# A change to a kernel

A Trainium2 kernel in Tile. Each change is traced through the code before it is run; then its result is given, and at the end why.

## The inputs

From the reference program:

~~~python
D_MODEL = 2048
BATCH = 1
SEQ = 128
DEPTH = 1
DEC_BATCH = 1
DEC_SEQ = 512
PAST_LEN = 128
GRID_W = 64
N_HEADS = 8
QK_NOPE_DIM = 128
ROPE_DIM = 64
V_DIM = 128
KV_RANK = 256
ATTN_W = N_HEADS * V_DIM
CONV_W = D_MODEL - ATTN_W
CONV_K = 3
Q_COLS = N_HEADS * (QK_NOPE_DIM + ROPE_DIM)
IN_COLS = Q_COLS + KV_RANK + ROPE_DIM + 3 * CONV_W
D_FF = -(-8 * D_MODEL // (3 * 256)) * 256
Q_BLOCK = 128
ROPE_THETA = 10000.0
EPS = 1e-6
kernel_name = "hybrid_mla_shortconv_diffusion_step"
_drawn_inputs = setup_inputs
def setup_inputs(seed: int = 0) -> dict:
    key = jax.random.key(seed)
    ks = jax.random.split(key, 24)
    f32 = jnp.float32
    def nrm(k, shape, s=1.0):
        return jax.random.normal(k, shape, f32) * s
    def gain(k, shape):
        return 1.0 + 0.05 * jax.random.normal(k, shape, f32)
    return {
        'x_prompt': nrm(ks[0], (BATCH, SEQ, D_MODEL)),
        'x_sample': nrm(ks[1], (DEC_BATCH, DEC_SEQ, D_MODEL)),
        'cache_ckv': nrm(ks[2], (DEC_BATCH, DEPTH, PAST_LEN, KV_RANK)),
        'cache_krope': nrm(ks[3], (DEC_BATCH, DEPTH, PAST_LEN, ROPE_DIM)),
        'c': nrm(ks[4], (DEC_BATCH, D_MODEL)),
        'c_ctx': nrm(ks[5], (D_MODEL,)),
        'w_ada': nrm(ks[6], (DEPTH, D_MODEL, 6 * D_MODEL), 0.5 * D_MODEL ** -0.5),
        'b_ada': nrm(ks[7], (DEPTH, 6 * D_MODEL), 0.02),
        'g_norm1': gain(ks[8], (DEPTH, D_MODEL)),
        'w_in': nrm(ks[9], (DEPTH, D_MODEL, IN_COLS), D_MODEL ** -0.5),
        'g_kv': gain(ks[10], (DEPTH, KV_RANK)),
        'w_uk': nrm(ks[11], (DEPTH, KV_RANK, N_HEADS, QK_NOPE_DIM), KV_RANK ** -0.5),
        'w_uv': nrm(ks[12], (DEPTH, KV_RANK, N_HEADS, V_DIM), KV_RANK ** -0.5),
        'w_conv': nrm(ks[13], (DEPTH, CONV_K, CONV_W), CONV_K ** -0.5),
        'g_attn_out': gain(ks[14], (DEPTH, ATTN_W)),
        'g_conv_out': gain(ks[15], (DEPTH, CONV_W)),
        'w_out': nrm(ks[16], (DEPTH, D_MODEL, D_MODEL), D_MODEL ** -0.5),
        'g_norm2': gain(ks[17], (DEPTH, D_MODEL)),
        'w_gate_up': nrm(ks[18], (DEPTH, D_MODEL, 2 * D_FF), D_MODEL ** -0.5),
        'w_down': nrm(ks[19], (DEPTH, D_FF, D_MODEL), D_FF ** -0.5),
        'g_final': gain(ks[20], (D_MODEL,)),
    }
def setup_inputs(seed=0):
    import zlib
    import numpy as np
    out = dict(_drawn_inputs(seed))
    spreads = {}
    factors = {'cache_krope': 3.351, 'g_attn_out': 5.654, 'g_conv_out': 5.62, 'g_norm2': 4.099}
    for name, (base, spread) in spreads.items():
        noise = np.random.default_rng([zlib.crc32(name.encode()), seed]).standard_normal(out[name].shape)
        drawn = base * np.exp(spread * noise) if base else spread * noise
        out[name] = __import__('jax').numpy.asarray(drawn.astype(out[name].dtype))
    for name, factor in factors.items():
        out[name] = (out[name] * factor).astype(out[name].dtype)
    return out
~~~

## The kernel

This version passes the check below.

~~~python
from contextlib import ExitStack
import numpy as np
import concourse.bacc as bacc
import concourse.bass as bass
import concourse.tile as tile
from concourse import mybir
from concourse.bass_utils import run_bass_kernel_spmd
F32 = mybir.dt.float32
F32R = mybir.dt.float32r
AF = mybir.ActivationFunctionType
ALU = mybir.AluOpType
AX = mybir.AxisListType
P = 128
D = 2048
KT = D // P
NH = 8
NOPE = 128
ROPE = 64
KVR = 256
CW = 1024
DFF = 5632
NMID = DFF // P
CHUNK = 4
NU = KT // 4
ND_U = (NMID - CHUNK) // 4
WINDOW = KT // 2
JOINS = (0, 1, 2, 3, 8, 9, 10, 11, 16, 17)
S = 512
C = 128
QK = NOPE + ROPE
SCALE = QK ** -0.5
EPS = 1e-6
GRID_W = 64
NR = 57
FIRST = dict(acc=2, aw=2, wr=3, wh=3, wl=3, T1=4, T2=3)
SECOND = dict(wr=3, ws=1, hl=3, T1=4, T2=3)
NEARLY = 8
GROUPS = [(0,), (1,)] + [(k, k + 1) for k in range(2, KT, 2)]
RATES = (0.82, 1.1, 0.83)
PRODUCTS = (("p1", 0, "b11", 322), ("p2", 1, "b21", 322), ("p6", 5, "t2", 322), ("p7", 3, "t3", 322),
            ("p4", 2, "t4", 322), ("p5", 4, "n1", 320), ("p3", 6, "b22", 320))
LAG = 1
_OFF = {}
def _columns(*names):
    n = 0
    for name, w in names:
        _OFF[name] = (n, n + w)
        n += w
    return n
NFIRST = _columns(("bada1", 2 * 32), ("g1", 2 * KT), ("gkv", 2), ("ctx", 2 * P), ("ctxkr", P), ("sel", 4))
NCONST = _columns(("bada2", 2 * 64), ("g2", 2 * KT), ("gattn", 8), ("gconv", 8), ("gfin", KT), ("wconv", 24), ("ident", P))
def build(nc, a):
    with tile.TileContext(nc, schedule_with_timeline_sim=True) as tc, ExitStack() as es:
        pool = es.enter_context(tc.tile_pool(name="sb", bufs=1))
        dram = es.enter_context(tc.tile_pool(name="dr", bufs=1, space=bass.MemoryType.DRAM))
        _emit(nc, tc, pool, dram, a)
def _emit(nc, tc, pool, dram, a):
    V, A, T, G = nc.vector, nc.scalar, nc.tensor, nc.gpsimd
    brief_pools, psums = ExitStack(), ExitStack()
    bpool, bufs = brief_pools.enter_context(tc.tile_pool(name="first", bufs=1, reuse_waits="tile")), FIRST
    psum = psums.enter_context(tc.tile_pool(name="ps", bufs=1, space=bass.MemoryType.PSUM, reuse_waits="tile"))
    def R(dtype=F32, shape=(P, 2, 320), name="r"):
        return pool.tile(list(shape), dtype, name=name, tag="R", bufs=NR)
    def T1(dtype=F32, shape=(P, 2, 320), name="t1"):
        return bpool.tile(list(shape), dtype, name=name, tag="T1", bufs=bufs["T1"])
    def T2(dtype=F32, shape=(P, 2, 320), name="t2"):
        return bpool.tile(list(shape), dtype, name=name, tag="T2", bufs=bufs["T2"])
    def dr(name, shape):
        return dram.tile(list(shape), F32, name=name, tag=name, bufs=1)
    def tagged(tag, shape, n=None, dtype=F32):
        return bpool.tile(list(shape), dtype, name=tag, tag=tag, bufs=n or bufs[tag])
    def small(shape, name, bufs=2):
        return tagged(name, shape, bufs)
    def psA():
        return psum.tile([P, 2, 512], F32, name="psA", tag="psA", bufs=2)
    def psB():
        return psum.tile([P, 512], F32, name="psB", tag="psB", bufs=4)
    def sam(t):
        return t[:, :, 0:256]
    def pro(t):
        return t[:, :, 256:320]
    def row(t):
        return t[:, :, 0:320]
    def two(ap, n):
        return ap.rearrange("p (j n) -> p j n", j=2)
    PARTS = ((0, sam), (1, pro))
    def last_of(engine):
        return next(i for i in reversed(nc.cur_bb.bb.instructions) if i.engine == engine.engine)
    class after:
        def __init__(self, *ins):
            self.c = [tc.issue_after(i) for i in ins]
        def __enter__(self):
            for c in self.c:
                c.__enter__()
        def __exit__(self, *e):
            for c in self.c:
                c.__exit__(*e)
    def split(hi, lo, src):
        A.copy(hi, src)
        return V.tensor_tensor(lo, src, hi.bitcast(F32), op=ALU.subtract)
    def split_mul(hi, lo, src, s):
        A.mul(hi, src, s)
        V.scalar_tensor_tensor(lo, src, s, hi.bitcast(F32), op0=ALU.mult, op1=ALU.subtract)
    def load(src, shape):
        raw = tagged("wr", shape)
        nc.sync.dma_start(raw, src)
        return raw
    def wsplit(raw):
        hi, lo = tagged("wh", raw.shape, dtype=F32R), tagged("wl", raw.shape, dtype=F32R)
        newest[V] = split(hi, lo, raw).ins
        background(2)
        return hi, lo
    def mm3(out, w, x, first, last, n=320, halves=(0, 1)):
        for i, (p, q) in enumerate(((0, 0), (0, 1), (1, 0))):
            for j in halves:
                newest[T] = T.matmul(out[:, j, 0:n], w[p], x[q][:, j, 0:n], start=first and i == 0, stop=last and i == 2).ins
    def fetch(dst, src):
        with after(newest[nc.sync]):
            newest[nc.sync] = nc.sync.dma_start(dst, src).ins
    newest = {}
    cc = R(F32, (P, KT, 2))
    newest[nc.sync] = nc.sync.dma_start(cc, a["cc"]).ins
    const = pool.tile([P, NCONST], F32, name="const")
    const1 = R(F32, (P, NFIRST))
    def cst(name, *dims):
        lo, hi = _OFF[name]
        ap = (const1 if name in ("bada1", "g1", "gkv", "ctx", "ctxkr", "sel") else const)[:, lo:hi]
        if len(dims) == 2:
            ap = ap.rearrange("p (a b) -> p a b", a=dims[0])
        return ap
    ident = cst("ident")
    bada = cst("bada2", 64, 2)
    ones = pool.tile([P, P], F32, name="ones")
    G.memset(ones, 1.0)
    eps = pool.tile([P, 1], F32, name="eps")
    G.memset(eps, EPS)
    sc = pool.tile([P, KT, 2], F32, name="sc")
    scp = R(F32, (P, KT, 32))
    G.memset(scp, 0.0)
    A.activation(sc, cc, AF.Silu)
    A.copy(scp[:, :, 0:2], sc)
    mod1 = pool.tile([P, KT, 2, 2], F32, name="mod1")
    mod2 = pool.tile([P, 64, 2], F32, name="mod2")
    def rstd(ssq, width, halves=(0, 1), out=None):
        out = out or R()
        v, t = T2(), T1()
        for j in halves:
            ps = psB()[:, 0:320]
            T.matmul(ps, ones, ssq[:, j, :], start=True, stop=True)
            A.activation(t[:, j, :], ps, AF.Ln, bias=eps, scale=1.0 / width)
            V.tensor_scalar(v[:, j, :], ps, 1.0 / width, EPS, op0=ALU.mult, op1=ALU.add)
        hs = slice(halves[0], halves[-1] + 1)
        vv, tt, oo = v[:, hs, :], t[:, hs, :], out[:, hs, :]
        A.activation(oo, tt, AF.Exp, scale=-0.5)
        V.tensor_tensor(tt, oo, oo, op=ALU.mult)
        V.scalar_tensor_tensor(tt, tt, -0.5, vv, op0=ALU.mult, op1=ALU.mult)
        V.scalar_tensor_tensor(oo, tt, 1.5, oo, op0=ALU.add, op1=ALU.mult)
        return out
    def add_sq(acc, t, first, e=G):
        if first:
            A.activation(acc, t, AF.Square)
        else:
            q = T2()
            qv = q if len(t.shape) == 3 else q[:, 0, :]
            A.activation(qv, t, AF.Square)
            e.tensor_tensor(acc, acc, qv, op=ALU.add)
    def ada1(g):
        pb = psB()
        for q in range(4):
            if q % 2:
                ws = [R(F32, (P, 2, 256)) for _ in range(2)]
                for i in range(2):
                    fetch(ws[i], a["ada1"][g, q, :, 2 * i:2 * i + 2])
            else:
                w = tagged("wr", (P, 4, 256))
                fetch(w, a["ada1"][g, q])
                ws = [w[:, 0:2], w[:, 2:4]]
            for i in range(2):
                for j in range(4):
                    T.matmul(pb[32 * j:32 * j + 32, 0:P], scp[:, 4 * q + 2 * i + j // 2, :],
                             ws[i][:, j // 2, (j % 2) * P:(j % 2 + 1) * P], start=q + i == 0, stop=q + i == 4)
        if g == 0:
            fetch(const1, a["const1"])
        ev = T2(F32, (P, 256), "ev")
        A.copy(ev[:, 0:P], pb[:, 0:P])
        T.matmul(pb[:, 256:260], ev[:, 0:P], cst("sel"), start=True, stop=True)
        b = cst("bada1").rearrange("p (s k v) -> p k s v", s=2, v=2)[:, g]
        V.tensor_tensor(mod1[:, g], two(pb[:, 256:260], 2), b, op=ALU.add)
        V.scalar_tensor_tensor(mod1[:, g, 1], mod1[:, g, 1], 1.0, cst("g1", KT, 2)[:, g, :], op0=ALU.add, op1=ALU.mult)
    def ada2(b):
        acc = [tagged("acc", (P, 1024)) for _ in range(2)]
        for k in range(KT):
            w = tagged("aw", (P, 1024))
            nc.sync.dma_start(w, a["ada2"][b, k])
            with after(newest[V]):
                for v in range(2):
                    if k == 0:
                        V.tensor_scalar(acc[v], w, sc[:, k, v:v + 1], None, op0=ALU.mult)
                    else:
                        V.scalar_tensor_tensor(acc[v], w, sc[:, k, v:v + 1], acc[v], op0=ALU.mult, op1=ALU.add)
            yield
        with after(newest[T]):
            pb, pt = psB(), psB()
            for h in range(2):
                for v in range(2):
                    for j in range(4):
                        T.matmul(pb[32 * j:32 * j + 32, (2 * h + v) * P:(2 * h + v + 1) * P], ones[:, 0:32],
                                 acc[v][:, (4 * h + j) * P:(4 * h + j + 1) * P], start=True, stop=True)
            ev = T2(F32, (P, 512), "ev")
            A.copy(ev, pb)
        yield
        with after(newest[T]):
            for c in range(4):
                T.transpose(pt[:, c * P:(c + 1) * P], ev[:, c * P:(c + 1) * P], ident)
            col = pt.rearrange("p (h v j x) -> p h j v x", h=2, v=2, j=4)[:, :, :, :, 0]
            fs = slice(8 * b, 8 * b + 8)
            V.tensor_tensor(mod2[:, fs, :].rearrange("p (h j) v -> p h j v", h=2), col,
                            bada[:, fs, :].rearrange("p (h j) v -> p h j v", h=2), op=ALU.add)
            if 4 <= b < 6:
                g = cst("g2", KT, 2)[:, 8 * (b - 4):8 * (b - 4) + 8, :]
                V.scalar_tensor_tensor(mod2[:, fs, :], mod2[:, fs, :], 1.0, g, op0=ALU.add, op1=ALU.mult)
        yield
        yield
    def ada2_steps():
        for b in (0, 1, 2, 4, 3, 5, 6, 7):
            yield from ada2(b)
    steps = ada2_steps()
    credit = [0.0, 0.0]
    def background(n):
        credit[0] += n * credit[1]
        while credit[0] >= 1:
            credit[0] -= 1
            next(steps, None)
    def rest_of_background():
        for _ in steps:
            pass
    def modulate(xk, sh, sc_):
        hi, lo = R(F32R, (P, 2, 322)), R(F32R, (P, 2, 322))
        for v, f in PARTS:
            split_mul(f(hi), f(lo), f(xk), sc_[:, v:v + 1])
        split(hi[:, :, 320:322], lo[:, :, 320:322], sh.unsqueeze(2).broadcast_to([P, 2, 2]))
        return hi, lo
    def scaled(ps, r, out=None):
        t, c2 = out or T1(), small([P, 2], "c2", 3)
        V.tensor_tensor(t, row(ps), r, op=ALU.mult)
        V.tensor_copy(c2, ps[:, :, 320])
        return t, c2
    def finish(ps, r, out=None):
        t, c2 = scaled(ps, r)
        o = R() if out is None else None
        for v, f in PARTS:
            A.activation(f(o) if out is None else out[v], f(t), AF.Identity, bias=c2[:, v:v + 1])
        return o
    hs = []
    part = [None] * NEARLY
    ssq = R()
    for k in GROUPS[0]:
        ada1(k)
    for gi, ks in enumerate(GROUPS):
        ws = {}
        for k in ks:
            x = T1()
            fetch(x, a["x"][k])
            raw = tagged("wr", (P, NEARLY, P))
            fetch(raw, a["w_early"][k])
            hs.append(modulate(x, mod1[:, k, 0], mod1[:, k, 1]))
            add_sq(ssq, x, k == 0)
            ws[k] = wsplit(raw)
        if gi + 1 < len(GROUPS):
            for k in GROUPS[gi + 1]:
                ada1(k)
        for m in range(NEARLY):
            ps = psA()
            for k in ks:
                mm3(ps, [t[:, m, :] for t in ws[k]], hs[k], k == ks[0], k == ks[-1], 322)
            if gi == 0:
                part[m] = R(F32, (P, 2, 322))
                V.tensor_copy(part[m], ps[:, :, 0:322])
            else:
                V.tensor_tensor(part[m], ps[:, :, 0:322], part[m], op=ALU.add)
    r1 = rstd(ssq, D)
    nc.sync.dma_start(const, a["const"])
    cos, sin = R(F32, (P, 2, 256)), R(F32, (P, 2, 256))
    nc.sync.dma_start(cos, a["rope"][0])
    nc.sync.dma_start(sin, a["rope"][1])
    def rope(p):
        o, t = R(), T2(F32, (P, 2, 256))
        V.tensor_tensor(sam(o), sam(p), cos, op=ALU.mult)
        for q in range(4):
            i, o_ = 32 * q, 32 * (q ^ 1)
            V.tensor_tensor(t[o_:o_ + 32], sam(p)[i:i + 32], sin[i:i + 32], op=ALU.mult)
        V.tensor_tensor(sam(o), sam(o), t, op=ALU.add)
        A.copy(pro(o), pro(p))
        return o
    ckv_h, ckv_l = [R(F32R, (P, 640)) for _ in range(2)], [R(F32R, (P, 640)) for _ in range(2)]
    prompt = R(F32, (P, 4, C))
    ckvp = prompt[:, 0:2, :]
    kr_h, kr_l = R(F32R, (P, 640)), R(F32R, (P, 640))
    krp = [prompt[:, 2 + i, :] for i in range(2)]
    qr, qn = [], []
    def early_ckv():
        ps = [finish(part[i], r1) for i in range(2)]
        q = R()
        add_sq(q, ps[0], True)
        add_sq(q, ps[1], False, V)
        rk = rstd(q, KVR)
        ctx = cst("ctx", 2, P)
        for i in range(2):
            n = T1()
            V.scalar_tensor_tensor(n, ps[i], cst("gkv")[:, i:i + 1], rk, op0=ALU.mult, op1=ALU.mult)
            split(ckv_h[i][:, 0:128], ckv_l[i][:, 0:128], ctx[:, i, :])
            split(two(ckv_h[i][:, 128:640], 256), two(ckv_l[i][:, 128:640], 256), sam(n))
            A.copy(two(ckvp[:, i, :], 64), pro(n))
        nc.scalar.dma_start(a["o_ckv"], ckvp)
    def early_kr():
        ko = rope(finish(part[2], r1))
        split(kr_h[:, 0:128], kr_l[:, 0:128], cst("ctxkr"))
        split(two(kr_h[:, 128:640], 256), two(kr_l[:, 128:640], 256), sam(ko))
        for i in range(2):
            G.memset(krp[i], 0.0)
            A.copy(two(krp[i][64 * i:64 * i + 64, :], 64), pro(ko)[64 * i:64 * i + 64])
        nc.scalar.dma_start(a["o_kr"], krp[0][0:64, :])
    def early_qr():
        qr.append(rope(finish(part[3 + len(qr)], r1)))
    def early_qn():
        qn.append(finish(part[7], r1))
    early = [early_ckv, early_kr, early_qr, early_qr, early_qr, early_qr, early_qn]
    def proj(w, xs, pieces=(0, 1), n=320):
        ps = psA()
        for i in pieces:
            ws = wsplit(load(w[:, 8 * i:8 * i + 8], (P, 8, P)))
            for k in range(8):
                mm3(ps, [t[:, k, :] for t in ws], xs[8 * (i - pieces[0]) + k], k == 0 and i == pieces[0],
                    k == 7 and i == pieces[-1], n)
        return ps
    def seq(t):
        return two(t[:, 0:S], 256), two(t[:, S:640], 64)
    credit[1] = RATES[0]
    wcv = cst("wconv", 8, 3)
    conv = [dr(f"conv{c}", (P, 640)) for c in range(8)]
    cssq = R()
    for c in range(8):
        z, y = T2(F32, (P, 640)), T2(F32, (P, 640))
        finish(proj(a["w_rest"][3 * c], hs, n=322), r1, seq(z))
        t, c2 = scaled(proj(a["w_rest"][3 * c + 1], hs, n=322), r1)
        for v, f in PARTS:
            V.scalar_tensor_tensor(seq(z)[v], f(t), c2[:, v:v + 1], seq(z)[v], op0=ALU.add, op1=ALU.mult)
        A.mul(y, z, wcv[:, c, 1:2])
        for lo, hi in ((0, S), (S, 640)):
            V.scalar_tensor_tensor(y[:, lo + 1:hi], z[:, lo:hi - 1], wcv[:, c, 0:1], y[:, lo + 1:hi],
                                   op0=ALU.mult, op1=ALU.add)
            V.scalar_tensor_tensor(y[:, lo:hi - 1], z[:, lo + 1:hi], wcv[:, c, 2:3], y[:, lo:hi - 1],
                                   op0=ALU.mult, op1=ALU.add)
        t, c2 = scaled(proj(a["w_rest"][3 * c + 2], hs, n=322), r1, R())
        for v, f in PARTS:
            V.scalar_tensor_tensor(f(t), f(t), c2[:, v:v + 1], seq(y)[v], op0=ALU.add, op1=ALU.mult)
        nc.scalar.dma_start(two(conv[c], 320), t)
        if early:
            early.pop(0)()
        add_sq(cssq, t, c == 0)
    credit[1] = RATES[1]
    for h in range(1, NH):
        qn.append(finish(proj(a["w_rest"][23 + h], hs, n=322), r1))
    del hs
    rc = rstd(cssq, CW, out=cssq)
    def kv_pair(pr):
        raw = load(a["w_kv"][pr], (P, 2, 2, 256))
        both = wsplit(raw)
        uk, uv = [t[:, 0] for t in both], [t[:, 1] for t in both]
        pk = R(F32, (P, 5, C))
        def keys(e):
            cs = slice(e * P, (e + 1) * P)
            ps = psA()
            for r in range(2):
                mm3(ps, [t[:, r, cs] for t in uk], (two(ckv_h[r], 320), two(ckv_l[r], 320)), r == 0, r == 1)
            kh, kl = R(F32R), R(F32R)
            split(kh, kl, row(ps))
            pb = psB()
            for r in range(2):
                T.matmul(pb[:, 0:C], raw[:, 0, r, cs], ckvp[:, r, :], start=r == 0, stop=r == 1)
            kp = pk[:, e, :]
            A.copy(kp, pb[:, 0:C])
            return kh, kl, kp
        vh, vl = [R(F32R, (P, 5, P)) for _ in range(2)], [R(F32R, (P, 5, P)) for _ in range(2)]
        for t0 in (0, 2, 4):
            n = min(2, 5 - t0)
            pb = psB()
            pv = pb.rearrange("p (t e d) -> p t e d", t=2, e=2)
            for t in range(t0, t0 + n):
                out = pb[:, (t - t0) * 256:(t - t0 + 1) * 256]
                ts = slice(t * P, (t + 1) * P)
                for r in range(2):
                    T.matmul(out, ckv_h[r][:, ts], uv[0][:, r, :], start=r == 0, stop=False)
                    T.matmul(out, ckv_h[r][:, ts], uv[1][:, r, :], start=False, stop=False)
                    T.matmul(out, ckv_l[r][:, ts], uv[0][:, r, :], start=False, stop=r == 1)
            for e in range(2):
                split(vh[e][:, t0:t0 + n, :], vl[e][:, t0:t0 + n, :], pv[:, 0:n, e, :])
        pb = psB()
        for r in range(2):
            T.matmul(pb[:, 0:256], ckvp[:, r, :], raw[:, 1, r, :], start=r == 0, stop=r == 1)
        vp = pk[:, 2:4, :].rearrange("p a b -> p (a b)")
        A.copy(vp, pb[:, 0:256])
        qp = pk[:, 4, :]
        A.mul(two(qp, 64), pro(qr[pr]), SCALE)
        return keys, [(vh[e], vl[e], vp[:, e * P:(e + 1) * P]) for e in range(2)], qp
    def q_split(h):
        pr, e = h // 2, h % 2
        qh, ql, qs = R(F32R, (P, S)), R(F32R, (P, S)), R(F32R, (P, S))
        split_mul(two(qh, 256), two(ql, 256), sam(qn[h]), SCALE)
        a0, b0 = 64 * e, 64 * (1 - e)
        split_mul(two(qs[a0:a0 + 64, :], 256), two(qs[b0:b0 + 64, :], 256), sam(qr[pr])[a0:a0 + 64], SCALE)
        qp = small([P, C], "qnp")
        A.mul(two(qp, 64), pro(qn[h]), SCALE)
        return qh, ql, qs, qp
    anchor = []
    def softmax(s, p):
        nm, sm = small([P, 1], "nm", 3), small([P, 1], "sm", 3)
        i = V.tensor_reduce(nm, s, axis=AX.XY if len(s.shape) == 3 else AX.X, op=ALU.max, negate=True)
        anchor[:] = [A.activation(p, s, AF.Exp, bias=nm, accum_out=sm).ins, i.ins]
        V.reciprocal(sm, sm)
        V.tensor_scalar(p, p, sm, None, op0=ALU.mult)
    attn = []
    assq = R()
    def scores(h, k, q, qrp, j):
        kh, kl, kp = k
        qh, ql, qs, qnp = q
        out = []
        for t in (2 * j, 2 * j + 1):
            ts = slice(t * P, (t + 1) * P)
            ps = psA()
            for i, (st, mv) in enumerate(((qh, kh), (qh, kl), (ql, kh), (qs, two(kr_h, 320)), (qs, two(kr_l, 320)))):
                for i2 in range(2):
                    T.matmul(ps[:, i2, 0:320], st[:, ts], mv[:, i2, :], start=i == 0, stop=i == 4)
            p = R()
            softmax(row(ps), p)
            out.append(p.rearrange("p a b -> p (a b)"))
        if j:
            pb = psB()
            T.matmul(pb[:, 0:C], qnp, kp, start=True, stop=False)
            T.matmul(pb[:, 0:C], qrp, krp[h % 2], start=False, stop=True)
            p = small([P, C], "pp")
            softmax(pb[:, 0:C], p)
            out.append(p)
        return out
    def values(h, v, j, p):
        vh, vl, vp = v
        if j == 0:
            attn.append(R())
        o = attn[h]
        po = psB()
        for k0 in (0, 2, 4):
            n = min(2, 5 - k0)
            pb = psB()
            for k in range(n):
                for t in range(2):
                    T.transpose(pb[:, k * 256 + t * P:k * 256 + (t + 1) * P], p[t][:, (k0 + k) * P:(k0 + k + 1) * P], ident)
            ph, pl = T1(F32R, (P, 2, 256)), T2(F32R, (P, 2, 256))
            split(ph[:, 0:n, :], pl[:, 0:n, :], two(pb, 256)[:, 0:n, :])
            for k in range(n):
                for i, (st, mv) in enumerate(((vh, ph), (vh, pl), (vl, ph))):
                    T.matmul(po[:, 0:256], st[:, k0 + k, :], mv[:, k, :], start=k0 + k == 0 and i == 0,
                             stop=k0 + k == 4 and i == 2)
        A.copy(o[:, j, 0:256], po[:, 0:256])
        if j:
            pb = psB()
            T.transpose(pb[:, 0:C], p[2], ident)
            pt = small([P, C], "pt")
            A.copy(pt, pb[:, 0:C])
            T.matmul(pb[:, 256:256 + C], vp, pt, start=True, stop=True)
            A.copy(pro(o), two(pb[:, 256:256 + C], 64))
            add_sq(assq, o, h == 0)
    def gain(t, g):
        hl = R(F32R), R(F32R)
        split_mul(*hl, t, g)
        return hl
    credit[1] = 0.0
    kv = kv_pair(0)
    k = kv[0](0)
    with after(last_of(A), last_of(V)):
        q = q_split(0)
    late = []
    todo = []
    for h in range(NH):
        for j in range(2):
            p = scores(h, k, q, kv[2], j)
            todo.append((h, kv[1][h % 2], j, p))
            if len(todo) > LAG:
                values(*todo.pop(0))
            if h == 6 and j == 0:
                late = list(anchor)
            if h < 6:
                next(steps)
            if j == 0 and h + 1 < NH:
                with after(*anchor):
                    kv2 = kv_pair(h // 2 + 1) if h % 2 else kv
                    k2, q2 = kv2[0]((h + 1) % 2), q_split(h + 1)
        if h + 1 < NH:
            kv, k, q = kv2, k2, q2
    while todo:
        values(*todo.pop(0))
    def add_gated(ps, r, m):
        t = T1()
        V.tensor_tensor(t, row(ps), r, op=ALU.mult)
        for v, f in PARTS:
            V.scalar_tensor_tensor(f(x1[m]), f(t), mod2[:, m, v:v + 1], f(x1[m]), op0=ALU.mult, op1=ALU.add)
    x1 = []
    credit[1] = RATES[2]
    na = []
    with after(*late):
        nv = []
        for k in range(8):
            t = R()
            nc.sync.dma_start(t, two(conv[k], 320))
            nv.append(gain(t, cst("gconv")[:, k:k + 1]))
        for m in range(KT):
            ps = proj(a["w_out"][m], nv, (0,))
            x1.append(R())
            nc.sync.dma_start(x1[m], a["x"][m])
            add_gated(ps, rc, m)
            if m >= 8:
                with after(last_of(A), last_of(V)):
                    na.append(gain(attn.pop(0), cst("gattn")[:, m - 8:m - 7]))
            if m == 12:
                with after(newest[T]):
                    ra = rstd(assq, CW, out=assq)
    del nv
    def sums(b1, b2, n):
        ta, tb = T1(F32, (P, 2, n)), T2(F32, (P, 2, n))
        V.tensor_tensor(ta[:, 0], b1[:, 1], b2[:, 1], op=ALU.subtract)
        V.tensor_tensor(ta[:, 1], b1[:, 1], b1[:, 0], op=ALU.subtract)
        V.tensor_tensor(tb[:, 0], b2[:, 1], ta[:, 1], op=ALU.subtract)
        V.tensor_tensor(tb[:, 1], b2[:, 0], tb[:, 0], op=ALU.subtract)
        return ta, tb
    def named(one, b, ta, tb):
        out = {"b11": (one[:, 0], one[:, 1])}
        for (hi, lo), names in ((b, ("b21", "b22")), (ta, ("t3", "n1")), (tb, ("t2", "t4"))):
            for k, name in enumerate(names):
                out[name] = hi[:, k], lo[:, k]
        return out
    def splits(b1, b2, n):
        ta, tb = sums(b1, b2, n)
        one = R(F32R, (P, 2, n))
        split(one[:, 0], one[:, 1], b1[:, 0])
        parts = []
        for t in (b2, ta, tb):
            parts.append((R(F32R, (P, 2, n)), R(F32R, (P, 2, n))))
            split(*parts[-1], t)
        return named(one, *parts)
    ssq = R()
    hs, us = [], []
    x1d = [dr(f"x1_{m}", (P, 640)) for m in range(KT)]
    rest_of_background()
    credit[1] = 0.0
    for m in range(KT):
        add_gated(proj(a["w_out"][m], na, (1,)), ra, m)
        add_sq(ssq, x1[m], m == 0, G if m < KT - 2 else V)
        u = (T1 if m % 2 else T2)(F32, (P, 2, 322))
        for v, f in PARTS:
            A.mul(f(u), f(x1[m]), mod2[:, 32 + m, v:v + 1])
        G.tensor_copy(u[:, 0, 320:322], mod2[:, 16 + m, :])
        G.memset(u[:, 1, 320:322], 0.0)
        nc.scalar.dma_start(two(x1d[m], 320), x1[m])
        us.append(u)
        if m % 2:
            hs.append(splits(*us, 322))
            us = []
    del na, x1
    psums.close()
    psum = psums.enter_context(tc.tile_pool(name="ps8", bufs=1, space=bass.MemoryType.PSUM, reuse_waits="tile"))
    brief_pools.close()
    bpool, bufs = brief_pools.enter_context(tc.tile_pool(name="second", bufs=1, reuse_waits="tile")), SECOND
    def psB():
        return psum.tile([P, 512], F32, name="bank", tag="bank", bufs=8)
    def weights(src):
        b, q = tagged("wr", (P, 2, 4, P)), tagged("ws", (P, 2, 4, P))
        nc.sync.dma_start(b, src)
        hl = tagged("hl", (P, 2, 2, 7, P), dtype=F32R)
        hi, lo = hl[:, 0], hl[:, 1]
        split(hi[:, :, 0:3], lo[:, :, 0:3], b[:, :, 1:4])
        V.tensor_tensor(q[:, :, 0:2], b[:, :, 1:4:2], b[:, :, 0:1].broadcast_to([P, 2, 2, P]), op=ALU.add)
        V.tensor_tensor(q[:, :, 2], q[:, :, 1], b[:, :, 1], op=ALU.add)
        V.tensor_tensor(q[:, :, 3], q[:, :, 2], b[:, :, 2], op=ALU.add)
        newest[V] = split(hi[:, :, 3:7], lo[:, :, 3:7], q).ins
        background(2)
        return hi, lo
    def seven(units):
        ps = {}
        for u, (src, xs) in enumerate(units):
            w = weights(src)
            for name, i, x, n in PRODUCTS:
                if u == 0:
                    ps[name] = psB()
                n = min(n, xs[0][x][0].shape[-1])
                for kp in range(2):
                    for t, (p, q) in enumerate(((0, 0), (0, 1), (1, 0))):
                        newest[T] = T.matmul(ps[name][:, 0:n], w[p][:, kp, i, :], xs[kp][x][q][:, 0:n],
                                             start=u + kp + t == 0, stop=u == len(units) - 1 and kp + t == 3).ins
        return ps
    parts = [dr(f"parts{i}", (P, 7, 640)) for i in range(2 * ND_U)]
    plain = [dr(f"plain{i}", (P, 2, 640)) for i in range(CHUNK)]
    def keep(dst, hi, t):
        A.copy(hi, t)
        V.tensor_tensor(t.bitcast(F32R), t, hi.bitcast(F32), op=ALU.subtract)
        nc.scalar.dma_start(two(dst[0], 320), hi.bitcast(F32))
        nc.scalar.dma_start(two(dst[1], 320), t)
    for i in range(NMID):
        ps = seven([(a["w_gu"][i, u], hs[2 * u:2 * u + 2]) for u in range(NU)])
        if i == 0:
            with after(newest[T]):
                r2 = rstd(ssq, D, out=ssq)
        e, g, up = T1(F32, (P, 2, 322)), T1(F32, (P, 2, 322)), T2(F32, (P, 2, 322))
        u2, u3, u4 = e[:, 0], e[:, 1], e[:, 0, 0:320]
        A.copy(u2, ps["p1"][:, 0:322])
        V.tensor_tensor(g[:, 0], ps["p2"][:, 0:322], u2, op=ALU.add)
        V.tensor_tensor(u2, u2, ps["p6"][:, 0:322], op=ALU.subtract)
        V.tensor_tensor(u3, u2, ps["p7"][:, 0:322], op=ALU.subtract)
        V.tensor_tensor(up[:, 0], ps["p4"][:, 0:322], u3, op=ALU.subtract)
        V.tensor_tensor(u4, u2[:, 0:320], ps["p5"][:, 0:320], op=ALU.subtract)
        V.tensor_tensor(up[:, 1, 0:320], ps["p5"][:, 0:320], u3[:, 0:320], op=ALU.subtract)
        V.tensor_tensor(g[:, 1, 0:320], ps["p3"][:, 0:320], u4, op=ALU.add)
        G.tensor_tensor(row(g), row(g), r2, op=ALU.mult)
        G.tensor_tensor(row(up), row(up), r2, op=ALU.mult)
        for v, f in PARTS:
            A.activation(f(g), f(g), AF.Silu, bias=g[:, 0, 320 + v:321 + v])
            V.scalar_tensor_tensor(f(up), f(up), up[:, 0, 320 + v:321 + v], f(g), op0=ALU.add, op1=ALU.mult)
        if i >= NMID - CHUNK:
            d = plain[i - NMID + CHUNK]
            keep((d[:, 0], d[:, 1]), T2(F32R), row(up))
        elif i % 2 == 0:
            b1 = up
        else:
            d = parts[i // 2]
            one = T2(F32R)
            split(one[:, 0], one[:, 1], b1[:, 0, 0:320])
            nc.scalar.dma_start(two(d[:, 0], 320), one.bitcast(F32))
            for k, t in enumerate((up, *sums(row(b1), row(up), 320))):
                keep((d[:, 2 * k + 1], d[:, 2 * k + 2]), T1(F32R), row(t))
    del hs, r2, ssq, b1
    there = {}
    visits = JOINS[-1] + WINDOW
    for n in range(visits):
        mp = n % (KT // 2)
        for u in range(ND_U):
            if JOINS[u] == n:
                there[u] = []
                for i in (2 * u, 2 * u + 1):
                    ts = [R(F32R) for _ in range(7)]
                    for k, t in enumerate(ts):
                        nc.gpsimd.dma_start(t, two(parts[i][:, k], 320))
                    there[u].append(named(ts[0], *zip(ts[1::2], ts[2::2])))
        ps = seven([(a["w_down"][u, n - JOINS[u]], xs) for u, xs in there.items()])
        for u in list(there):
            if n == JOINS[u] + WINDOW - 1:
                del there[u]
        ps = {k: p[:, 0:320] for k, p in ps.items()}
        e, ya, yb = T1(), T1(), T2()
        u2, u3 = e[:, 0], e[:, 1]
        A.copy(u2, ps["p1"])
        V.tensor_tensor(ya[:, 0], ps["p2"], u2, op=ALU.add)
        V.tensor_tensor(u2, u2, ps["p6"], op=ALU.subtract)
        V.tensor_tensor(u3, u2, ps["p7"], op=ALU.subtract)
        V.tensor_tensor(yb[:, 0], ps["p4"], u3, op=ALU.subtract)
        V.tensor_tensor(u2, u2, ps["p5"], op=ALU.subtract)
        V.tensor_tensor(yb[:, 1], ps["p5"], u3, op=ALU.subtract)
        V.tensor_tensor(ya[:, 1], ps["p3"], u2, op=ALU.add)
        for i, t in enumerate((ya, yb)):
            m = 2 * mp + i
            for v, f in PARTS:
                A.mul(f(t), f(t), mod2[:, 48 + m, v:v + 1])
            nc.gpsimd.dma_start(two(x1d[m], 320), t, accum_op=ALU.add)
    mids = [(R(F32R), R(F32R)) for _ in range(CHUNK)]
    for i in range(CHUNK):
        for k, t in enumerate(mids[i]):
            nc.gpsimd.dma_start(t, two(plain[i][:, k], 320))
    ws = []
    for mp in range(8):
        raw = tagged("wr", (P, 2, CHUNK, P))
        nc.sync.dma_start(raw, a["w_tail"][mp])
        for e in range(2):
            ws.append((R(F32R, (P, CHUNK, P)), R(F32R, (P, CHUNK, P))))
            split(*ws[-1], raw[:, e])
    x1 = [R() for _ in range(KT)]
    for i in range(KT):
        m = (2 * visits + i) % KT
        nc.sync.dma_start(x1[m], two(x1d[m], 320))
    def rstd_tokens(ssq, n):
        ps, c = psB(), n // P
        v, t, y = (small([P, 3], s, 1)[:, 0:c] for s in ("rv", "rt", "ry"))
        col = ps[:, n:n + c]
        for i in range(c):
            T.matmul(col[:, i:i + 1], ssq[:, i * P:(i + 1) * P], ones[:, 0:1], start=True, stop=True)
        A.activation(t, col, AF.Sqrt, bias=eps, scale=1.0 / D)
        V.tensor_scalar(v, col, 1.0 / D, EPS, op0=ALU.mult, op1=ALU.add)
        V.reciprocal(y, t)
        V.tensor_tensor(t, y, y, op=ALU.mult)
        V.scalar_tensor_tensor(t, t, -0.5, v, op0=ALU.mult, op1=ALU.mult)
        V.scalar_tensor_tensor(y, t, 1.5, y, op0=ALU.add, op1=ALU.mult)
        for i in range(c):
            T.matmul(ps[:, i * P:(i + 1) * P], y[:, i:i + 1].broadcast_to([P, P]), ident, start=True, stop=True)
        return ps[:, 0:n]
    def out_y(ms, cs, n, off, rf):
        o = T1(F32, (P, len(ms), n))
        for i, m in enumerate(ms):
            V.scalar_tensor_tensor(two(o[:, i], n // 2), x1[m][:, :, cs], cst("gfin")[:, m:m + 1], two(rf, n // 2),
                                   op0=ALU.mult, op1=ALU.mult)
        nc.sync.dma_start(a["o_y"][:, ms[0]:ms[-1] + 1, off:off + n], o)
    rf = None
    for c0, c1, off in ((128, 320, 0), (0, 128, 384)):
        n = 2 * (c1 - c0)
        fssq = R(F32, (P, n))
        for m in range(KT):
            pb = psB()
            for kk in range(CHUNK):
                for i, (p, q) in enumerate(((0, 0), (0, 1), (1, 0))):
                    T.matmul(two(pb[:, 0:n], n // 2), ws[m][p][:, kk, :], mids[kk][q][:, :, c0:c1],
                             start=kk + i == 0, stop=kk == CHUNK - 1 and i == 2)
            newest[T] = last_of(T)
            for v, lo, hi in ((0, c0, min(c1, 256)), (1, 256, c1)):
                if lo < hi:
                    xo = x1[m][:, :, lo:hi]
                    V.scalar_tensor_tensor(xo, two(pb[:, 0:n], n // 2)[:, :, lo - c0:hi - c0], mod2[:, 48 + m, v:v + 1], xo,
                                           op0=ALU.mult, op1=ALU.add)
            sq = two(fssq if m == 0 else T2(F32, (P, n)), n // 2)
            A.activation(sq, x1[m][:, :, c0:c1], AF.Square)
            newest[V] = last_of(V)
            if m:
                e = V if m > KT - 3 else G
                e.tensor_tensor(two(fssq, n // 2), two(fssq, n // 2), sq, op=ALU.add)
            if off and m == 2:
                with after(newest[T]):
                    rf = rstd_tokens(last, 384)
            if off and 4 <= m < KT - 2:
                with after(newest[V]):
                    for i in range((m - 4) * KT // 10, (m - 3) * KT // 10):
                        out_y([i], slice(128, 320), 384, 0, rf)
        last = fssq
    rf = rstd_tokens(last, 256)
    for ms in ([0], [1], [2, 3], [4, 5], [6, 7], [8, 9], [10, 11], [12, 13], [14], [15]):
        out_y(ms, slice(0, 128), 256, 384, rf)
    psums.close()
    brief_pools.close()
def _cols(w, m):
    return np.ascontiguousarray(w.reshape(KT, P, m, P).transpose(2, 1, 0, 3))
def _blocks(w):
    return np.stack([w[..., 0, 1, :], w[..., 0, 0, :], w[..., 1, 0, :], w[..., 1, 1, :]], axis=-2)
def _feat(v):
    return v.reshape(-1, P).T
def _select():
    s = np.zeros((P, 4), np.float32)
    for j in range(4):
        for v in range(2):
            s[32 * j + v, 2 * (j % 2) + v] = 1.0
    return s
def _tables():
    rows = S // GRID_W
    row = np.repeat(np.arange(rows, dtype=np.float32), GRID_W)
    col = np.tile(np.arange(GRID_W, dtype=np.float32), rows)
    nf = ROPE // 4
    inv = np.float32(10000.0) ** (-np.arange(nf, dtype=np.float32) / np.float32(nf))
    ang = np.concatenate([row[:, None] * inv, col[:, None] * inv], axis=-1).astype(np.float32)
    cos, sin = np.cos(ang).T, np.sin(ang).T
    return np.ascontiguousarray(np.stack([np.concatenate([cos] * 4), np.concatenate([sin, -sin] * 2)])
                                .reshape(2, P, 2, 256).astype(np.float32))
def _arrays(i):
    i = {k: np.asarray(v) for k, v in i.items()}
    d = {}
    xs, xp = i["x_sample"][0], i["x_prompt"][0]
    x = np.concatenate([xs[:256], xp[:64], xs[256:], xp[64:]])
    d["x"] = np.ascontiguousarray(x.T.reshape(KT, P, 2, 320))
    dup = lambda v: np.repeat(_feat(v)[:, :, None], 2, axis=2).reshape(P, -1)
    ctxT = i["cache_ckv"][0, 0].T
    krT = i["cache_krope"][0, 0].T
    bada = dup(i["b_ada"][0])
    d["const1"] = np.ascontiguousarray(np.concatenate([
        bada[:, :64], dup(i["g_norm1"][0]), _feat(i["g_kv"][0]),
        ctxT.reshape(2, P, P).transpose(1, 0, 2).reshape(P, -1),
        np.concatenate([krT, krT]),
        _select(),
    ], axis=1))
    d["const"] = np.ascontiguousarray(np.concatenate([
        bada[:, 64:], dup(i["g_norm2"][0]), _feat(i["g_attn_out"][0]), _feat(i["g_conv_out"][0]), _feat(i["g_final"]),
        i["w_conv"][0].T.reshape(8, P, 3).transpose(1, 0, 2).reshape(P, -1),
        np.eye(P, dtype=np.float32),
    ], axis=1))
    d["cc"] = np.ascontiguousarray(np.stack([_feat(i["c"][0]), _feat(i["c_ctx"])], axis=2))
    wa = i["w_ada"][0]
    d["ada1"] = np.ascontiguousarray(wa[:, :2 * D].reshape(4, 4, P, 2, KT, P).transpose(4, 0, 2, 1, 3, 5)
                                     .reshape(KT, 4, P, 4, 256))
    d["ada2"] = np.ascontiguousarray(wa[:, 2 * D:].reshape(KT, P, 8, 1024).transpose(2, 0, 1, 3))
    w = i["w_in"][0]
    o1 = NH * QK
    o2 = o1 + KVR
    o3 = o2 + ROPE
    heads = w[:, :o1].reshape(D, NH, QK)
    kr = w[:, o2:o3]
    early = np.concatenate([w[:, o1:o2], kr, kr, heads[:, :, NOPE:].reshape(D, -1), heads[:, :NEARLY - 7, :NOPE].reshape(D, -1)], axis=1)
    d["w_early"] = np.ascontiguousarray(early.reshape(KT, P, NEARLY, P))
    bg, cg, u = (w[:, o3 + n * CW:o3 + (n + 1) * CW].reshape(D, 8, P) for n in range(3))
    trip = np.stack([u, cg, bg], axis=2).reshape(D, -1)
    d["w_rest"] = _cols(np.concatenate([trip, heads[:, NEARLY - 7:, :NOPE].reshape(D, -1)], axis=1), 39 - NEARLY)
    uk, uv = i["w_uk"][0].reshape(2, P, 4, 256), i["w_uv"][0].reshape(2, P, 4, 256)
    d["w_kv"] = np.ascontiguousarray(np.stack([uk, uv]).transpose(3, 2, 0, 1, 4))
    wo = i["w_out"][0]
    d["w_out"] = _cols(np.concatenate([wo[CW:], wo[:CW]]), KT)
    gu = i["w_gate_up"][0].reshape(NU, 2, 2, P, 2, NMID, P).transpose(5, 0, 3, 1, 2, 4, 6)
    d["w_gu"] = np.ascontiguousarray(_blocks(gu))
    wd = i["w_down"][0]
    dn = wd[:ND_U * 4 * P].reshape(ND_U, 2, 2, P, KT // 2, 2, P).transpose(0, 4, 3, 1, 2, 5, 6)
    order = (np.array(JOINS)[:, None] + np.arange(WINDOW)) % (KT // 2)
    d["w_down"] = np.ascontiguousarray(_blocks(dn[np.arange(ND_U)[:, None], order]))
    d["w_tail"] = np.ascontiguousarray(wd[ND_U * 4 * P:].reshape(CHUNK, P, 8, 2, P).transpose(2, 1, 3, 0, 4))
    d["rope"] = _tables()
    return d
_OUTS = {"o_y": (P, KT, S + C), "o_ckv": (P, 2, C), "o_kr": (ROPE, C)}
def kernel(**inputs):
    arrays = _arrays(inputs)
    nc = bacc.Bacc("TRN2", target_bir_lowering=False, num_devices=1, dynamic_dma_scratch_size=1024)
    aps = {n: nc.dram_tensor(n, v.shape, F32, kind="ExternalInput").ap() for n, v in arrays.items()}
    for n, s in _OUTS.items():
        aps[n] = nc.dram_tensor(n, s, F32, kind="ExternalOutput").ap()
    build(nc, aps)
    res = run_bass_kernel_spmd(nc, [arrays], core_ids=[0]).results[0]
    y = res["o_y"].transpose(1, 0, 2).reshape(D, S + C)
    a, b = y[:, :384].reshape(D, 2, 192), y[:, 384:].reshape(D, 2, P)
    ys = np.ascontiguousarray(np.concatenate([b, a[:, :, :P]], axis=2).reshape(D, S).T)[None]
    yp = np.ascontiguousarray(a[:, :, P:].reshape(D, C).T)[None]
    ckv = np.ascontiguousarray(res["o_ckv"].transpose(2, 1, 0).reshape(C, KVR))[None, None]
    kr = np.ascontiguousarray(res["o_kr"].T)[None, None]
    return yp, ys, ckv, kr
~~~

## The check

Each version is built for the chip and then run in the instruction-level simulator with its race detector on. The run must end, and the outputs must be finite and agree with the reference within bounds. A version can fail by a data race, a semaphore race, a deadlock, NaN or inf, wrong values, a read of memory that it has not written, or a refusal by the build. The simulator fills memory that was never written with NaN and refuses most reads of bytes that still belong to an earlier tile. Tile gives a tile its slot at its first write; tiles of one tag take their slots in the order in which the code first writes them, while other ready work may be reordered; a deadlock over slots is found when the kernel is built.

## Change 1, to the kernel above

~~~diff
--- before.py
+++ after.py
@@ -39,6 +39,7 @@
 RATES = (0.82, 1.1, 0.83)
 PRODUCTS = (("p1", 0, "b11", 322), ("p2", 1, "b21", 322), ("p6", 5, "t2", 322), ("p7", 3, "t3", 322),
             ("p4", 2, "t4", 322), ("p5", 4, "n1", 320), ("p3", 6, "b22", 320))
+LASTING = (10, 11, 12, 13)
 LAG = 1
 _OFF = {}
 def _columns(*names):
@@ -47,7 +48,7 @@
         _OFF[name] = (n, n + w)
         n += w
     return n
-NFIRST = _columns(("bada1", 2 * 32), ("g1", 2 * KT), ("gkv", 2), ("ctx", 2 * P), ("ctxkr", P), ("sel", 4))
+NFIRST = _columns(("bada1", 2 * 32), ("g1", 2 * KT), ("gkv", 2), ("ctx", 2 * P), ("ctxkr", P), ("sel", 2))
 NCONST = _columns(("bada2", 2 * 64), ("g2", 2 * KT), ("gattn", 8), ("gconv", 8), ("gfin", KT), ("wconv", 24), ("ident", P))
 def build(nc, a):
     with tile.TileContext(nc, schedule_with_timeline_sim=True) as tc, ExitStack() as es:
@@ -176,14 +177,15 @@
                 fetch(w, a["ada1"][g, q])
                 ws = [w[:, 0:2], w[:, 2:4]]
             for i in range(2):
-                for j in range(4):
-                    T.matmul(pb[32 * j:32 * j + 32, 0:P], scp[:, 4 * q + 2 * i + j // 2, :],
-                             ws[i][:, j // 2, (j % 2) * P:(j % 2 + 1) * P], start=q + i == 0, stop=q + i == 4)
+                for j in range(2):
+                    c = 64 * i + 32 * j
+                    T.matmul(pb[c:c + 32, 0:256], scp[:, 4 * q + 2 * i + j, :], ws[i][:, j, :], start=q == 0, stop=q == 3)
         if g == 0:
             fetch(const1, a["const1"])
         ev = T2(F32, (P, 256), "ev")
-        A.copy(ev[:, 0:P], pb[:, 0:P])
-        T.matmul(pb[:, 256:260], ev[:, 0:P], cst("sel"), start=True, stop=True)
+        A.copy(ev, pb[:, 0:256])
+        for i in range(2):
+            T.matmul(pb[:, 256 + 2 * i:258 + 2 * i], ev[:, i * P:(i + 1) * P], cst("sel"), start=True, stop=True)
         b = cst("bada1").rearrange("p (s k v) -> p k s v", s=2, v=2)[:, g]
         V.tensor_tensor(mod1[:, g], two(pb[:, 256:260], 2), b, op=ALU.add)
         V.scalar_tensor_tensor(mod1[:, g, 1], mod1[:, g, 1], 1.0, cst("g1", KT, 2)[:, g, :], op0=ALU.add, op1=ALU.mult)
@@ -469,8 +471,8 @@
             T.matmul(pb[:, 256:256 + C], vp, pt, start=True, stop=True)
             A.copy(pro(o), two(pb[:, 256:256 + C], 64))
             add_sq(assq, o, h == 0)
-    def gain(t, g):
-        hl = R(F32R), R(F32R)
+    def gain(t, g, brief=False):
+        hl = [tagged(tag, (P, 2, 320), dtype=F32R) if brief else R(F32R) for tag in ("acc", "aw")]
         split_mul(*hl, t, g)
         return hl
     credit[1] = 0.0
@@ -498,12 +500,13 @@
             kv, k, q = kv2, k2, q2
     while todo:
         values(*todo.pop(0))
-    def add_gated(ps, r, m):
+    def add_gated(x, ps, r, m):
         t = T1()
         V.tensor_tensor(t, row(ps), r, op=ALU.mult)
         for v, f in PARTS:
-            V.scalar_tensor_tensor(f(x1[m]), f(t), mod2[:, m, v:v + 1], f(x1[m]), op0=ALU.mult, op1=ALU.add)
-    x1 = []
+            V.scalar_tensor_tensor(f(x), f(t), mod2[:, m, v:v + 1], f(x), op0=ALU.mult, op1=ALU.add)
+        nc.scalar.dma_start(two(x1d[m], 320), x)
+    x1d = [dr(f"x1_{m}", (P, 640)) for m in range(KT)]
     credit[1] = RATES[2]
     na = []
     with after(*late):
@@ -513,13 +516,15 @@
             nc.sync.dma_start(t, two(conv[k], 320))
             nv.append(gain(t, cst("gconv")[:, k:k + 1]))
         for m in range(KT):
-            ps = proj(a["w_out"][m], nv, (0,))
-            x1.append(R())
-            nc.sync.dma_start(x1[m], a["x"][m])
-            add_gated(ps, rc, m)
+            x = R()
+            nc.sync.dma_start(x, a["x"][m])
+            add_gated(x, proj(a["w_out"][m], nv, (0,)), rc, m)
+            if m == 13:
+                rest_of_background()
+                credit[1] = 0.0
             if m >= 8:
                 with after(last_of(A), last_of(V)):
-                    na.append(gain(attn.pop(0), cst("gattn")[:, m - 8:m - 7]))
+                    na.append(gain(attn.pop(0), cst("gattn")[:, m - 8:m - 7], m > 13))
             if m == 12:
                 with after(newest[T]):
                     ra = rstd(assq, CW, out=assq)
@@ -548,23 +553,25 @@
         return named(one, *parts)
     ssq = R()
     hs, us = [], []
-    x1d = [dr(f"x1_{m}", (P, 640)) for m in range(KT)]
-    rest_of_background()
-    credit[1] = 0.0
+    x1 = {}
     for m in range(KT):
-        add_gated(proj(a["w_out"][m], na, (1,)), ra, m)
-        add_sq(ssq, x1[m], m == 0, G if m < KT - 2 else V)
-        u = (T1 if m % 2 else T2)(F32, (P, 2, 322))
+        for i in range(m, min(m + 2, KT)):
+            if i not in x1:
+                x1[i] = R()
+                nc.sync.dma_start(x1[i], two(x1d[i], 320))
+        x = x1[m]
+        add_gated(x, proj(a["w_out"][m], na, (1,)), ra, m)
+        add_sq(ssq, x, m == 0, G if m < KT - 2 else V)
+        u = (R if m in LASTING else T1 if m % 2 else T2)(F32, (P, 2, 322))
         for v, f in PARTS:
-            A.mul(f(u), f(x1[m]), mod2[:, 32 + m, v:v + 1])
+            A.mul(f(u), f(x), mod2[:, 32 + m, v:v + 1])
         G.tensor_copy(u[:, 0, 320:322], mod2[:, 16 + m, :])
         G.memset(u[:, 1, 320:322], 0.0)
-        nc.scalar.dma_start(two(x1d[m], 320), x1[m])
         us.append(u)
         if m % 2:
             hs.append(splits(*us, 322))
             us = []
-    del na, x1
+    del na, x1, x
     psums.close()
     psum = psums.enter_context(tc.tile_pool(name="ps8", bufs=1, space=bass.MemoryType.PSUM, reuse_waits="tile"))
     brief_pools.close()
@@ -746,10 +753,10 @@
 def _feat(v):
     return v.reshape(-1, P).T
 def _select():
-    s = np.zeros((P, 4), np.float32)
+    s = np.zeros((P, 2), np.float32)
     for j in range(4):
         for v in range(2):
-            s[32 * j + v, 2 * (j % 2) + v] = 1.0
+            s[32 * j + v, v] = 1.0
     return s
 def _tables():
     rows = S // GRID_W
~~~

### Trace

1. The diff, in order:
- `LASTING` is a new tuple (10..13).
- "sel" shrinks from 4 columns to 2.
- `ada1` issues four 256-column matmuls per `q` into bank `pb`, copies 256 columns to `ev` (T2), and does two `sel` matmuls.
- `gain` gains `brief`, taking slots of tags "acc" and "aw".
- `add_gated` takes `x` and stores it to DRAM `x1d[m]`.
- The first output loop uses a short-lived `x` (tag R); `rest_of_background()` moves to m == 13; the gains of m = 14, 15 are brief.
- The second loop reloads `x1[i]` from `x1d`, one ahead, and `u` of m = 10..13 uses R.
- `_select` becomes (P, 2).

2. `ada1` output rows. `c = 64 * i + 32 * j` gives 0, 32, 64, 96, and the operand is `scp[:, 4 * q + 2 * i + j, :]`. For q=0 the chunks are 0,1,2,3, for q=3 they are 12,13,14,15, so each chunk is used once. The array `ada1` is laid out (g, q, p, chunk, s*128+x), so `ws[i][:, j, :]` is chunk 2i+j with 256 columns, for both the tagged load and the R halves. Each quadrant opens with `start=q == 0` and closes with `stop=q == 3`. Could one quadrant's start clear another's bits? The Trainium skill's PSUM page makes the cleared zone bank × written quadrants, and these four are distinct. It closes.

3. The fold. All 128 rows of `pb[:, 0:256]` are written; rows 2..31 of each quadrant are products with the zeros of `scp`, hence finite. `s[32 * j + v, v] = 1.0` sums the four quadrants per v. Columns 256+2i and 257+2i receive s=i, v=0,1. That is the order `two(pb[:, 256:260], 2)` expects against `p k s v`. The second `start=True` clears bits of the bank, not data, so columns 256:258 survive. `NFIRST` is 64+32+2+256+128+2 = 484 floats, inside a 644-float R slot.

4. Brief gains. Does "acc"/"aw" still belong to `ada2`? Each has 2 slots of 1024 floats; a (P, 2, 320) tile needs 640. `rest_of_background()` at m == 13 emits every remaining `ada2` step before the gains of m = 14 and 15, and `credit[1] = 0.0` follows. A generator with nothing left cannot ask for these tags. The gains take exactly two of each, released only by the last `proj`. The last `ada2` `acc` tiles are freed by its `ones` matmuls, which depend on no gain. The dtype F32R is written by `A.mul` and the V subtraction, as in R tiles.

5. Moved background steps. `mod2` columns 0..15 (b=0,1) feed the first loop, and come long before; columns up to 63 are complete at m == 13, before the second loop's reads. The steps sit inside `with after(*late)`, which adds edges only on A and V to old instructions. `last_of(A)` may now be the scalar DMA store of `x`. That store depends on V's update and on T of the same m, neither of which needs the gain being queued behind it. No cycle.

6. DRAM traffic. Who writes `x1d[m]` before the reload? The first loop's `add_gated` for the same m, whole (P, 640). The reload, update and second store form a chain through `x`; Tile tracks DRAM tiles, and semaphores come from it. The Trainium skill's DMA page warns that one queue gives no order between dependent DMAs, and the tile dependency supplies the wait. The second store follows both halves' updates, since it reads `x` entire.

7. R slots in the first loop. At m=13: `nv` 16, `rc`, `ra`, two attn left, 12 gain tiles, one or two `x`: about 34 of 57. Fewer than before, because the kept `x1` are gone.

8. R slots in the second loop, the tight spot. Fixed holders: 12 `na` tiles, `ra`, `ssq` = 14. A pair gives 7. After the pair of m=8,9: 14 + 35 + x1[10] = 50. Then x1[11], u10, x1[12], u11 in write order: peak 54, falling to 52 once x1[10] and x1[11] are stored, squared and multiplied. Pair (10,11): `one` makes 53, u10 frees, 52; the `b2` split makes 54, u11 frees, 53; `ta` 55; `tb` 57. It fits exactly in NR = 57.

9. Next in order is x1[13], with all 57 held: 14 fixed, 42 of `hs`, and x1[12]. x1[12] cannot be released before u12 is written, and u12 comes after x1[13] in R order. Is this a deadlock? The slots must come from `na`, that is from the matmuls of m=15. Those need `psA` (2 slots): m=14 needs t12's read of ps12, m=15 needs t13's read of ps13. `V.tensor_tensor(t, row(ps), r...)` needs neither x1[13] nor an R slot, only T1. T1 has 4: t12 ends after updating x1[12], t13 stays, and ta of pair (12,13) comes later. So T(14) and T(15) run, using wr/wh/wl slots that do not depend on R. All `na` tiles then release, 12 R slots appear, and x1[13] loads.

10. Could the waiting x1[13] DMA block the weight loads on `nc.sync`? Its slot is not free, so it is not ready, while the later weight loads are; the stated scheduling lets other ready work pass. Their tag is "wr", so tag order does not tie them to R.

11. The end. After `na` frees: 42 + `ssq` + `ra` + x1[13], x1[14], u12, u13 = 48; pair (12,13) leads to 49 + 2 + x1[14], and the last pair reaches 56 + `ssq` = 57 once x1[15] and `ra` have gone. u14 (T2), q15, and tb (T2) take three T2 slots at most, with q15 freed by the V add. u15 and ta fit T1.

12. Prefetch bounds: `range(m, min(m + 2, KT))` stops at 15. `del na, x1, x` names existing locals; `x1` is rebound to a list before `out_y` uses it. R slots hold (P, 2, 322) as other R tiles do.

13. Weighing. Sums, selectors and DRAM order close. The riskiest access is the x1[13] load at a full R tag, closed by t12 and t13 freeing `psA` without x1[13], so that m=15's matmuls release `na`. The forecast is a pass, with slot deadlock as the remaining doubt.

Verdict before the run: it passes the check (chance of passing: 82 in 100).

### Result

The version passed the check.

## Why change 1 passed

A near version deadlocked:

~~~text
DeadlockException: Deadlock detected!
Tile acc_9334 (needed by I-9336, InstActivation from kernel.py::103) is waiting for a slot of tag 'acc' (without tag= or offset=, a tile's tag is its name) of pool 'first' (bufs=2); all of that tag's slots are held by acc_8755, acc_8756.
Tile wh_9678 (needed by I-9680, InstTensorCopy from kernel.py::100) is waiting for a slot of tag 'wh' (without tag= or offset=, a tile's tag is its name) of pool 'first' (bufs=3); all of that tag's slots are held by wh_9449, wh_9517, wh_9608.
[cut]
~~~

From that version to this one:

~~~diff
--- before.py
+++ after.py
@@ -520,4 +520,7 @@
             nc.sync.dma_start(x, a["x"][m])
             add_gated(x, proj(a["w_out"][m], nv, (0,)), rc, m)
+            if m == 13:
+                rest_of_background()
+                credit[1] = 0.0
             if m >= 8:
                 with after(last_of(A), last_of(V)):
@@ -551,6 +554,4 @@
     ssq = R()
     hs, us = [], []
-    rest_of_background()
-    credit[1] = 0.0
     x1 = {}
     for m in range(KT):
~~~

The easiest break is the borrowed tags. With `brief` true, `gain` takes its tiles from "acc" and "aw", two slots each, which `ada2` also uses. An `ada2` block holds both `acc` slots until its `ones` matmuls, and reaching them needs an `aw` tile for every `k`. Tiles of one tag are first written in code order. So `rest_of_background()` at `m == 13`, followed by `credit[1] = 0.0`, puts every `acc` and `aw` of `ada2` before the gains of m = 14 and 15. Their holders then finish without any gain.

The near version left the two lines after the loop. Its message has `acc_9334`, needed by an InstActivation (likely the `A.mul` in `split_mul`, in the gain of m = 14), waiting on `acc_8755` and `acc_8756`, likely an unfinished block's pair. That block's remaining `aw` tiles come in code after the gain's own `aw` tile, which `split_mul` writes only after the waiting `hi`, so the cycle closes. The waiting `wh_9678` is likely a consequence. In the kernel before the change the gains used tag R, so the late drain was harmless.

The rule that tiles of one tag are first written in code order comes from the stated check; that both `acc` slots were still held comes from the message.

The other tight place, 57 of 57 R slots before `x1[13]`, opens because the last `proj` can release `na`.

On a chip. No chip run of this version is shown, and a pass in the simulator leaves that open.

The trace in hindsight. The forecast was right. Step 4 decided it: all `ada2` steps are emitted before the two brief gains, which is exactly the order the near version lacked. Recounting agrees: 484 floats in `const1`, 34 R slots at m = 13, 14 fixed in the second loop, and 14 + 42 + 1 = 57 before `x1[13]`. The pass settles the slot-deadlock doubt of steps 9 to 11 for this build. Step 10 leaned on the stated freedom to reorder ready work, not on a printed scheduler line.

To carry over. When a change lets a new user borrow pool tags that a background generator also fills, check that no holder of their slots needs, to finish, a tile of the generator under any of those tags that is emitted after the borrower's first write; emitting every remaining tile of the generator under all of those tags first, as here, ensures it. Check too that the slots' holders can finish without the borrower.
